# A change to a kernel

A Trainium2 kernel in Tile. Each change is traced through the code before it is run; then its result is given, and at the end why.

## The inputs

From the reference program:

~~~python
D_MODEL = 1024
BATCH = 1
SEQ = 1024
DEPTH = 1
DEC_BATCH = 8
DEC_SEQ = 8
PAST_LEN = 4096
PAGE_SIZE = 128
N_HEADS = 8
N_KV_HEADS = 2
HEAD_DIM = 64
GQA_GROUP = N_HEADS // N_KV_HEADS
IDX_HEADS = 8
IDX_DIM = 64
TOPK_MAX = 256
Q_BLOCK = 128
GLA_HEADS = 4
GLA_DK_TOT = D_MODEL // 2
GLA_DV_TOT = D_MODEL
GLA_DK = GLA_DK_TOT // GLA_HEADS
GLA_DV = GLA_DV_TOT // GLA_HEADS
GATE_RANK = 16
GATE_TAU = 16.0
GLA_CHUNK = 64
D_FF = 4 * D_MODEL
NORM_EPS = 1e-5
DN_ALPHA = (2 * DEPTH) ** 0.25
DN_BETA = (8 * DEPTH) ** -0.25
PROJ_SPLITS = (
    ('q_a', N_HEADS * HEAD_DIM),
    ('k_a', N_KV_HEADS * HEAD_DIM),
    ('v_a', N_KV_HEADS * HEAD_DIM),
    ('q_i', IDX_HEADS * IDX_DIM),
    ('k_i', IDX_DIM),
    ('w_i', IDX_HEADS),
    ('q_b', GLA_DK_TOT),
    ('k_b', GLA_DK_TOT),
    ('v_b', GLA_DV_TOT),
    ('g_b', GLA_DV_TOT),
    ('a_b', GATE_RANK),
    ('gate_a', D_MODEL),
    ('gate_b', D_MODEL),
)
kernel_name = 'dsa_gla_gated_hybrid_step'
def setup_inputs(seed: int = 0) -> dict:
    key = jax.random.key(seed)
    ks = jax.random.split(key, 24)
    f32 = jnp.float32
    n_pages = PAST_LEN // PAGE_SIZE
    used = DEC_BATCH * n_pages
    n_pool = used + max(1, used // 4)
    def nrm(k, shape, scale):
        return jax.random.normal(k, shape, f32) * scale
    page_table = jax.random.permutation(ks[0], n_pool)[:used].reshape(DEC_BATCH, n_pages).astype(jnp.int32)
    return {
        'x_prompt': nrm(ks[1], (BATCH, SEQ, D_MODEL), 1.0),
        'x_sample': nrm(ks[2], (DEC_BATCH, DEC_SEQ, D_MODEL), 1.0),
        'cache_k': nrm(ks[3], (DEPTH, n_pool, PAGE_SIZE, N_KV_HEADS, HEAD_DIM), 1.0),
        'cache_v': nrm(ks[4], (DEPTH, n_pool, PAGE_SIZE, N_KV_HEADS, HEAD_DIM), 1.0),
        'cache_kidx': nrm(ks[5], (DEPTH, n_pool, PAGE_SIZE, IDX_DIM), 1.0),
        'state_gla': nrm(ks[6], (DEPTH, DEC_BATCH, GLA_HEADS, GLA_DK, GLA_DV), 0.5),
        'page_table': page_table,
        'w_in': nrm(ks[7], (DEPTH, D_MODEL, D_IN), D_MODEL ** -0.5),
        'w_alpha2': nrm(ks[8], (DEPTH, GATE_RANK, GLA_DK_TOT), GATE_RANK ** -0.5),
        'b_alpha': nrm(ks[9], (DEPTH, GLA_DK_TOT), 0.1),
        'gla_norm_g': 1.0 + nrm(ks[10], (DEPTH, GLA_DV), 0.02),
        'w_attn_o': nrm(ks[11], (DEPTH, N_HEADS * HEAD_DIM, D_MODEL), (N_HEADS * HEAD_DIM) ** -0.5),
        'w_gla_o': nrm(ks[12], (DEPTH, GLA_DV_TOT, D_MODEL), GLA_DV_TOT ** -0.5),
        'w_out': nrm(ks[13], (DEPTH, D_MODEL, D_MODEL), DN_BETA * D_MODEL ** -0.5),
        'ln1_g': 1.0 + nrm(ks[14], (DEPTH, D_MODEL), 0.02),
        'ln1_b': nrm(ks[15], (DEPTH, D_MODEL), 0.02),
        'w_ff1': nrm(ks[16], (DEPTH, D_MODEL, D_FF), D_MODEL ** -0.5),
        'w_ff2': nrm(ks[17], (DEPTH, D_FF, D_MODEL), DN_BETA * D_FF ** -0.5),
        'ln2_g': 1.0 + nrm(ks[18], (DEPTH, D_MODEL), 0.02),
        'ln2_b': nrm(ks[19], (DEPTH, D_MODEL), 0.02),
    }
def setup_inputs(seed=0):
    import zlib
    import numpy as np
    out = dict(_drawn_inputs(seed))
    spreads = {}
    factors = {'gla_norm_g': 25.03,
     'ln1_g': 2.757,
     'ln1_b': 2.762,
     'ln2_g': 8.436,
     'ln2_b': 8.232,
     'cache_k': 3.815,
     'cache_v': 2.992,
     'cache_kidx': 3.147}
    for name, (base, spread) in spreads.items():
        noise = np.random.default_rng([zlib.crc32(name.encode()), seed]).standard_normal(out[name].shape)
        drawn = base * np.exp(spread * noise) if base else spread * noise
        out[name] = __import__('jax').numpy.asarray(drawn.astype(out[name].dtype))
    for name, factor in factors.items():
        out[name] = (out[name] * factor).astype(out[name].dtype)
    return out
~~~

## The kernel

This version passes the check below. Parts that the changes do not touch are left out, as marked.

~~~python
from collections import deque
from contextlib import ExitStack
import numpy as np
import concourse.bacc as bacc
import concourse.bass as bass
import concourse.tile as tile
from concourse import bass_utils, mybir
from concourse._compat import with_exitstack
from concourse.masks import make_identity
F32 = mybir.dt.float32
F32R = mybir.dt.float32r
BF = mybir.dt.bfloat16
# ... lines 13 to 15 left out
OP = mybir.AluOpType
# ... lines 17 to 19 left out
P = 128
TP = 1024
TS = 64
T = TP + TS
# ... lines 24 to 31 left out
CH = ((0, 384), (384, 384), (768, 320))
# ... lines 33 to 35 left out
NPG = 34
QIS = 4
NPX = 8
NBP = 32
NBS = 6
NRW = 6
NBW = 5
# ... lines 43 to 49 stand in the diff
IFROM = 7
LATE_I = 1.5
VAHEAD = 1
# ... lines 53 to 59 stand in the diff
DEEP = 2
TS_SLACK = 3.0
# ... lines 62 to 70 left out
M_GL = 0.0
# ... lines 72 to 77 left out
WLATE = 4.0
def f32(ap):
    return ap.bitcast(F32)
# ... lines 81 to 84 left out
class Clock:
    def __init__(self, uses):
        self.uses, self.left, self.seen, self.key = uses, {}, {}, {}
        self.free, self.owed, self.short = {}, {}, []
        self.t = dict.fromkeys(("pe", "dve", "act", "pool", "sp"), 0.0)
        self.ring = {}
        self.fly = deque(maxlen=8)
        self.written = {}
        self.used = {}
        self.after = {}
# ... lines 95 to 98 left out
        self.pinned = set()
    def take(self, tile, name, tag, bufs):
        k = (name, self.seen.get((name, None), 0))
        self.seen[name, None] = k[1] + 1
        n = tile.tensor.name
        self.key[n] = k
        self.seen[k] = 0
        if self.uses:
            free = self.free.setdefault(tag, [0.0] * bufs)
            self.left[n] = (self.uses.get(k, 0), tag)
            if free:
                t = min(free)
                free.remove(t)
            else:
                t = self.t["pe"] + 3.0
                self.owed[tag] = self.owed.get(tag, 0) + 1
                self.short.append((tag, name))
            self.after[n] = t
        return tile
# ... lines 118 to 143 left out
    def bank(self, tile):
        name = tile.tensor.name
        self.psum.add(name)
        free = [i for i in range(8) if self.banks[i] is None or self.banks[i] not in self.pinned]
        i = min(free, key=lambda i: self.used.get(self.banks[i], 0.0))
        self.after[name] = self.used.get(self.banks[i], 0.0)
        self.banks[i] = name
# ... lines 151 to 158 left out
            return 0.069 + n * {"reciprocal": 0.00625, "tensor_tensor_scan": 0.0021}.get(op, 0.00104) + 0.06 * (aps > 3)
# ... lines 160 to 179 left out
        outs = [k[n] for n in ("out", "accum_out") if isinstance(k.get(n), bass.AP)]
# ... lines 181 to 190 left out
        held = e in self.shared and self.locks(e, op, outs, ins)
# ... lines 192 to 222 left out
        self.clock, self.raw, self.name = clock, raw, name
# ... lines 224 to 231 left out
    def __init__(self, clock, gen, engines=("dve", "act"), slack=2.0, margin=None):
        self.clock, self.gen, self.engines, self.slack = clock, gen, engines, slack
        self.margin = MARGIN if margin is None else margin
        self.need, self.cond, self.done = (), None, False
# ... lines 236 to 253 left out
        self.clock = clock
        self.streams = []
    def add(self, gen, engines=("dve", "act"), slack=2.0, margin=None, at=None):
        s = Stream(self.clock, gen, engines, slack, margin)
        self.streams.insert(len(self.streams) if at is None else at, s)
        return s
    def run(self, until):
        c = self.clock
        while not all(s.done for s in list(until)):
# ... lines 263 to 280 left out
def hybrid_step(ctx, tc, A, O, uses):
    nc = tc.nc
    clock = Clock(uses)
    eng = [Engine(clock, r, n) for r, n in ((nc.tensor, "pe"), (nc.vector, "dve"), (nc.scalar, "act"), (nc.gpsimd, "pool"), (nc.sync, "sp"))]
    pe, dve, act, pool, sp = eng
    psum = ctx.enter_context(tc.tile_pool(name="psum", bufs=8, space=PSUM))
    dram = ctx.enter_context(tc.tile_pool(name="dram", bufs=1, space=DRAM))
    consts = ctx.enter_context(tc.tile_pool(name="consts", bufs=1))
    both = ctx.enter_context(tc.tile_pool(name="both", bufs=1))
# ... lines 290 to 293 left out
    ob_s = [dram.tile([P, T], F32, name=f"ob_s{f}") for f in range(8)]
# ... lines 295 to 297 left out
    def bank(name, pin=False):
        t = psum.tile([P, 512], F32, name=name, tag="bank", bufs=8)
        clock.bank(t)
        if pin:
            clock.pinned.add(t.tensor.name)
        return t
    def unpin(t):
        clock.pinned.discard(t.tensor.name)
    def const(name, shape, dt=F32):
        return consts.tile(shape, dt, name=name, tag=name, bufs=1)
    def xpage(name, dt=F32, shape=(P, 2, 384)):
        return clock.take(both.tile(list(shape), dt, name=name, tag="px", bufs=NPX), name, "px", NPX)
# ... lines 310 to 321 left out
def front(ph, tc, env, A, O):
    nc = tc.nc
    clock = env["clock"]
    pe, dve, act, pool, sp = env["eng"]
    bank, unpin, const, idf = env["bank"], env["unpin"], env["const"], env["idf"]
    qa_s, ka_s, va_s, ob_s, at_s, ga_s = (env[n] for n in ("qa_s", "ka_s", "va_s", "ob_s", "at_s", "ga_s"))
    pgs = ph.enter_context(tc.tile_pool(name="pgs", bufs=1))
    env["deep"] = 1 << 30
    env["alone"] = ()
    gpool = ph.enter_context(tc.tile_pool(name="csg", bufs=1))
    phase = ph.enter_context(ExitStack())
    cs = [phase.enter_context(tc.tile_pool(name="csa", bufs=1, reuse_waits="tile"))]
    order = Order(clock)
    def page(name, dt=F32, shape=None):
        return clock.take(pgs.tile(shape or [P, T], dt, name=name, tag="pg", bufs=NPG), name, "pg", NPG)
    def small(name, n=512, dt=F32, p=P):
        if n * (1 if dt == I8 else 4) <= 1024:
            return clock.take(pgs.tile([p, n], dt, name=name, tag="sh", bufs=NSH), name, "sh", NSH)
        return clock.take(pgs.tile([p, n], dt, name=name, tag="sm", bufs=NSM), name, "sm", NSM)
    def tiny(name, n=8, dt=F32, p=P):
        return clock.take(pgs.tile([p, n], dt, name=name, tag="ty", bufs=24), name, "ty", 24)
    def cst(name, shape, dt=F32):
        return clock.take(cs[0].tile(shape, dt, name=name, tag=name, bufs=1), name, "cst " + name, 1)
    def csg(name, shape, dt=F32):
        return clock.take(gpool.tile(shape, dt, name=name, tag=name, bufs=1), name, "csg " + name, 1)
    def sub(out, a, b, late=0.0):
        n = out.free_size() if callable(out.free_size) else out.free_size
        if clock.t["pool"] + 0.0021 * n < clock.t["dve"] + 0.00104 * n + late:
# ... lines 350 to 355 stand in the diff
            act.activation(x, x, AF.Copy, scale=r)
        else:
# ... lines 358 to 364 left out
    def w_load(i):
        src, kt, m = jobs[i][0]
        pages = []
        for k0 in range(0, kt, 1024 // m):
            kn = min(1024 // m, kt - k0)
            r = page(f"wr{i}_{k0}", F32, [P, kn, m])
            sp.dma_start(r, src[:, k0:k0 + kn, :])
            pages.append([r, None, kn])
        wt[i] = pages
    def w_split(i):
        for n, e in enumerate(wt[i]):
            r = e[0]
# ... lines 377 to 384 stand in the diff
            while state["dma"] <= min(state["split"] + (1 if i < env["deep"] else 2), len(jobs) - 1):
                w_load(state["dma"])
                state["dma"] += 1
# ... lines 388 to 393 stand in the diff
                ls.append(l[:, k, :])
        return hs, ls
    W1 = A["w1"]
    jobs.append([(W1[4], 8, P), None, None])
    jobs.append([(W1[0], 8, P), None, None])
    w_load(0)
    state["dma"] = 1
# ... lines 401 to 403 left out
    for c, (c0, n) in enumerate(CH):
# ... lines 405 to 449 left out
    for c, (c0, n) in enumerate(CH):
# ... lines 451 to 486 left out
    for _ in range(NGA):
# ... lines 488 to 493 left out
    gn5 = csg("gn5", [P, 2])
# ... lines 495 to 518 left out
        dve.tensor_scalar(gn5, gn5, 0.5, None, op0=OP.mult)
# ... lines 520 to 531 left out
    def fmajor(w, c, name):
        c0, n = CH[c]
        ps = bank(name, True)
        yield from mm3(ps[:, :n], w[0], w[1], [x[:, c0:c0 + n] for x in xh], [x[:, c0:c0 + n] for x in xl])
        unpin(ps)
# ... lines 537 to 542 left out
    wtok = cst("wtok", [P, 8, 8])
    def to_stacks(ps, c, st):
        c0, n = CH[c]
# ... lines 546 to 554 stand in the diff
        def run(w):
# ... lines 556 to 562 stand in the diff
    def misc_job(w):
        for c in range(3):
            c0, n = CH[c]
# ... lines 566 to 576 left out
        sp.dma_start(O["kidxT"], misc[0:64])
        flags.add("misc")
    flags = set()
    def wtok_job():
        yield lambda: "misc" in flags
        yield [misc]
        pw = bank("pw")
        for t in range(8):
            pe.transpose(pw[:, t * 8:(t + 1) * 8], misc[96:104, t * P:(t + 1) * P], idf[96:104, 96:104])
        act.activation(wtok, pw[:, :64].rearrange("p (a b) -> p a b", b=8), AF.Copy, scale=float(np.float32(8.0 ** -0.5)))
    def qa_job(f):
        def run(w):
# ... lines 589 to 595 stand in the diff
    scp = {}
    qz = page("qz", F32R, [P, 4, 2, P])
    def idx_prompt():
        yield lambda: s_wtok.done
        for grp in ((7,), (6,), (5,), (4, 2)):
            pg = page(f"sc{grp[0]}")
            o = 0
            for qt in grp:
                scp[qt] = pg[:, o:o + (qt + 1) * P]
# ... lines 605 to 607 left out
        for h in range(8):
            yield lambda: h in qis
            q = qis.pop(h)
# ... lines 611 to 640 left out
    def idx_sample():
# ... lines 642 to 662 left out
        yield lambda: s_pg.done and "scores" in flags
# ... lines 664 to 668 left out
        yield lambda: s_ip.done
        def chunk(p, kh, kl, n):
            ps = bank("pss")
            pe.matmul(ps[:, :n], qz[:, p, 0, :], kh, start=True, stop=False)
            pe.matmul(ps[:, :n], qz[:, p, 0, :], kl, start=False, stop=False)
            pe.matmul(ps[:, :n], qz[:, p, 1, :], kh, start=False, stop=True)
# ... lines 675 to 684 stand in the diff
        for qq in range(4):
            po = [bank("po0", True), bank("po1", True)]
            pend = None
            for p in range(4):
# ... lines 689 to 694 left out
                kh, kl = raw.pop(n)
                for e in range(2):
                    s = slice(e * 512, e * 512 + 512)
# ... lines 698 to 706 stand in the diff
            for e in range(2):
                o = ss[qq % 2][own, e * 512:(e + 1) * 512]
                act.activation(o, po[e][oth], AF.Copy)
                dve.tensor_tensor(o, o, po[e][own], op=OP.add)
                unpin(po[e])
# ... lines 712 to 717 stand in the diff
        yield [po]
        t1 = small("t1", 64, p=64)
# ... lines 720 to 727 left out
    def ka_job(w):
        st = [page(f"ka{i}", F32R) for i in range(4)]
        for c in range(3):
            c0, n = CH[c]
            s = slice(c0, c0 + n)
# ... lines 733 to 758 left out
        order.add(va_tail(vf.pop(0)), at=0)
    def va_tail(vf):
        yield [vf]
        for i in range(2):
            vp = page(f"vp{i}", F32R, [P, 4, 2, 2, 64])
            pt = bank("pvt")
# ... lines 765 to 772 left out
        pt = bank("pvt")
# ... lines 774 to 776 left out
    mk = {}
    MKP = ((7, 6), (5, 4, 2), (3, 1, 0))
    class Grp:
        def __init__(self, name, tiles, sign=0, cst_=None):
# ... lines 781 to 828 left out
        dve.scalar_tensor_tensor(out, eq[:, :w], -1.0, gt[:, :w], op0=OP.add, op1=OP.add)
        yield ()
# ... lines 831 to 836 stand in the diff
            for qt in grp:
                mk[qt] = msk[:, o:o + (qt + 1) * P]
                o += (qt + 1) * P
        for j, qt in enumerate(qts):
            yield from fin(scp[qt], g.u[:, j:j + 1].bitcast(F32), mk[qt], gte)
            pool.tensor_scalar(mk[qt], mk[qt], BIG, None, op0=OP.mult)
    def top_first():
        yield lambda: s_ip.done
# ... lines 845 to 916 left out
        ps = pairs(prt[:, 0:2])
# ... lines 918 to 934 left out
        ps = pairs(prt[:, 0:2])
# ... lines 936 to 1026 left out
    def gla(h):
# ... lines 1028 to 1032 left out
        ps = bank("psas")
# ... lines 1034 to 1038 left out
        act.activation(kts[:TS], ps[:TS, P:2 * P], AF.Copy)
        dve.tensor_sub(kts[TS:], ps[:TS, P:2 * P], f32(kts[:TS]))
        vh, vl = small("gvh", 256, F32R), small("gvl", 256, F32R)
# ... lines 1042 to 1047 stand in the diff
        def half(i):
            st[i] = page(f"gst{i}", F32, [P, 4, 256])
            sp.dma_start(st[i], A["state"][4 * i:4 * i + 4, h].rearrange("b k v -> k b v"))
        half(0)
        def sample():
# ... lines 1053 to 1056 left out
            for i in range(2):
                kz = small("gkz", 512, F32R).rearrange("p (a b) -> p a b", b=P)
                pool.tensor_tensor(kz, f32(kts)[:, None, :].to_broadcast([P, 4, P]),
                                   brow[:, 4 * i:4 * i + 4, None].to_broadcast([P, 4, P]), op=OP.mult)
                yield [st[i], qz]
                for b in range(4):
                    pe.matmul(po[:TS, :256], qz[:, 4 * i + b, :], st[i][:, b, :], start=False, stop=i == 1 and b == 3)
# ... lines 1064 to 1085 stand in the diff
                s = slice((4 * i + j) * P, (4 * i + j + 1) * P)
                pe.matmul(ps[:, j * P:(j + 1) * P], k[:, s], q[:, s], start=True, stop=True)
            at = small("gat", 512).rearrange("p (a b) -> p a b", b=P)
            act.activation(at, ps.rearrange("p (a b) -> p a b", b=P), AF.Copy)
            pool.affine_select(at, at, pattern=[[0, 4], [1, P]], compare_op=OP.is_ge, fill=0.0, base=0, channel_multiplier=-1)
            yield ()
            ps = bank("pskt")
            for j in range(4):
                s = slice((4 * i + j) * P, (4 * i + j + 1) * P)
                pe.transpose(ps[:, j * P:(j + 1) * P], k[:, s], idf)
            kt = small("gkt", 512).rearrange("p (a b) -> p a b", b=P)
            act.activation(kt, ps.rearrange("p (a b) -> p a b", b=P), AF.Copy)
            return at, kt
        smp = sample()
        S = Sm = None
        at, kt = yield from quads(0)
        for ci in range(8):
# ... lines 1103 to 1105 left out
            pu = bank("pu")
            pe.matmul(pu[:, :256], kt[:, ci % 4, :], v, start=True, stop=True)
            po = bank("po", True)
            pe.matmul(po[:, :256], at[:, ci % 4, :], v, start=True, stop=ci == 0)
            u = small("u", 256)
            act.activation(u, pu[:, :256], AF.Copy, scale=g["lm"][:, ci:ci + 1])
# ... lines 1112 to 1118 left out
                pe.matmul(po[:, :256], q[:, s], Sm, start=False, stop=True)
            unpin(po)
            if ci == 0:
# ... lines 1122 to 1131 stand in the diff
            act.activation(v, po[:, :256], AF.Copy)
            if ci == 3:
                at, kt = at2, kt2
        yield from smp
        sp.dma_start(O["gla_p"][h], S)
# ... lines 1137 to 1142 left out
        for _ in range(4):
# ... lines 1144 to 1147 left out
        for ci in range(9):
            v = (va, vb)[ci // 4][:, ci % 4, :] if ci < 8 else vs[:TS]
            m = P if ci < 8 else TS
            act.activation(v, v, AF.Copy, scale=y[:m, ci:ci + 1])
# ... lines 1152 to 1157 stand in the diff
            o = g["o"]
            js = slice(j * P, (j + 1) * P)
# ... lines 1160 to 1165 stand in the diff
                for tt in range(c0 // P, (c0 + n + P - 1) // P):
                    x0 = tt * P - c0
                    if tt < 8:
# ... lines 1169 to 1178 stand in the diff
            for c in range(3):
                c0, n = CH[c]
                ps = yield from fmajor(w, c, f"gate{i}{f}_{c}")
# ... lines 1182 to 1188 left out
    def loadq(i):
        if i < len(units):
            qt, hp = units[i]
            qs[i] = clock.take(cs[0].tile([P, 2, P], F32R, name=f"qq{qt}{hp}", tag="qq", bufs=3), f"qq{qt}{hp}", "qq", 3)
# ... lines 1193 to 1201 left out
    def at_load():
        yield lambda: s_gl.done and s_tp.done and s_tq.done and state["job"] >= mark["start"]
        phase.close()
        cs[0] = ph.enter_context(tc.tile_pool(name="csb", bufs=1, reuse_waits="tile"))
# ... lines 1206 to 1208 left out
    def at_soft():
        yield lambda: ("v", 0) in kv
        def expo(x):
            p, mx, w = x[2], x[3], (x[0][0] + 1) * P
            act.activation(p[:, :w], p[:, :w], AF.Exp, scale=0.125, bias=mx[:, 2:3], accum_out=mx[:, 3:4])
# ... lines 1214 to 1219 stand in the diff
                soft.append((x[0], [d[2] for d in done]))
                done.clear()
        done = []
        fly = deque()
        for i, (qt, hp) in enumerate(units):
            yield lambda: len(soft) < 2
            loadq(i + 2)
            q = qs.pop(i)
# ... lines 1228 to 1235 left out
            for h in range(2):
                p = pair[:, h] if w <= 512 else page("pp", F32, [P, TP])
                mx = tiny("mx", 4)
                for j in range(nk):
# ... lines 1240 to 1245 left out
                    dve.tensor_tensor_reduce(out=p[:, k0:k0 + n], in0=ps[:, :n], in1=mk[qt][:, k0:k0 + n], scale=1.0, scalar=NEG,
# ... lines 1247 to 1250 left out
                fly.append(((qt, hp), h, p, mx))
                if len(fly) > 1:
                    yield [fly[-2][3][:, 2:3]]
# ... lines 1254 to 1266 stand in the diff
            yield [po]
# ... lines 1268 to 1284 stand in the diff
                if tails[0][1] is None:
                    tails.popleft()
        for _ in units:
            yield lambda: len(soft) > 0
            (qt, hp), pd = soft[0]
            vp = kv["v", hp // 2]
            po = bank("pov", True)[:, :256]
            pend = deque()
            def flush(kt, m, hl, last):
                for j in range(m):
                    for e in range(2):
                        pe.matmul(po, vp[:, kt + j], hl[:, e, 256 * j:256 * j + 256],
                                  start=kt + j + e == 0, stop=last and j == m - 1 and e == 1)
            for kt in range(0, qt + 1, 2):
                yield pd
                m = min(2, qt + 1 - kt)
                pt = bank("ppt")[:, :256 * m]
                for j in range(m):
                    for h in range(2):
# ... lines 1304 to 1323 stand in the diff
            yield tails[0][1]
            step()
    qsc = float(np.float32(P ** -0.5))
    jobs[0][1] = misc_job
    def job(src, run, cond=None):
        jobs.append([src, run, cond])
# ... lines 1330 to 1332 left out
    for f in range(1, 4):
        job(wtile(f), qi_job(f), lambda f=f: len(qis) <= QIS)
    job(wtile(5), ka_job)
    job(wtile(6), va_job)
# ... lines 1337 to 1340 left out
        for _ in range(n):
# ... lines 1342 to 1345 left out
    for h in range(4):
        job(wtile(11 + 2 * h), qkb_job(h, "q", qsc))
        job(wtile(12 + 2 * h), qkb_job(h, "k", 1.0))
        job((A["wvb"][h], 8, 256), vb_job(h))
        more_gates(0)
        if h:
            mark["start"] = len(jobs) + 2
            for j in range(2):
                job(wtile(19 + 2 * (h - 1) + j), g_job(h - 1, j), lambda h=h: "o" in G[h - 1])
    more_gates(NGATE)
    for j in range(2):
        job(wtile(25 + j), g_job(3, j), lambda: "o" in G[3])
    more_gates(16)
    ob = []
    late = deque()
    merge_at = len(jobs)
# ... lines 1362 to 1368 stand in the diff
                if j == 0:
                    obr.append(page(f"obl{k}", F32R))
                if len(fly) >= OBFLY:
                    yield [fly.popleft()]
                sp.dma_start(f32(obr[k][:, s]), ob_s[k][:, s])
                fly.append(f32(obr[k][:, s]))
                gone.append((k, s))
    def ob_split():
        for c, (c0, n) in enumerate(CH):
            s = slice(c0, c0 + n)
# ... lines 1379 to 1414 left out
    at = {}
    mix_at = len(jobs)
# ... lines 1417 to 1441 left out
        ps = bank("pma", True)[:, :CH[c][1]]
        r = [at[k, c] for k in range(4)]
        yield from mm3(ps, w[0], w[1], [x[0] for x in r], [x[1] for x in r])
        unpin(ps)
        g, t = gp.pop(i)
        dve.scalar_tensor_tensor(g, g, 1.0, ps, op0=OP.add, op1=OP.mult)
# ... lines 1448 to 1493 left out
    def main():
# ... lines 1495 to 1506 left out
        while late:
            late.popleft()()
    def heads():
        for h in range(4):
            yield from gla(h)
    def decays():
        for h in range(4):
            g = G[h]
            yield lambda: s_la.done and "q" in g and "k" in g and (h < 2 or "o" in G[h - 2])
            yield from gla_pre(h)
            g["pre"] = True
    s_wtok = order.add(wtok_job(), engines=())
    s_va = []
# ... lines 1520 to 1530 stand in the diff
    order.add(ob_load(), engines=(), at=0)
    order.add(ob_split(), slack=1.0, at=2)
    s_pv = order.add(at_pv(), margin=M_PV, at=1)
    s_sf = order.add(at_soft(), margin=M_SF, at=2)
    env.update(ka_n=ka_n, v_n=v_n, ix_k=ix_k, ix_v=ix_v, p_b=p_b, p_q=p_q)
    order.run([s_ip, s_is])
    order.run(list(order.streams))
def back(ph, tc, env, A, O):
    nc = tc.nc
    pe, dve, act, pool, sp = env["eng"]
    clock, bank, unpin, const, lnp = (env[n] for n in ("clock", "bank", "unpin", "const", "lnp"))
    idf = env["idf"]
    order = Order(clock)
    at_s, ga_s = env["at_s"], env["ga_s"]
    ka_n, v_n, ix_k, ix_v, p_b, p_q = (env[n] for n in ("ka_n", "v_n", "ix_k", "ix_v", "p_b", "p_q"))
    pgs = ph.enter_context(tc.tile_pool(name="bpg", bufs=1, reuse_waits="tile"))
    def page(name, dt=F32R):
        return clock.take(pgs.tile([P, 2, 384], dt, name=name, tag="pg", bufs=NBP), name, "bpg", NBP)
    xpage = env["xpage"]
    def wide(name, dt=F32R, shape=(P, 2, 512)):
        return clock.take(pgs.tile(list(shape), dt, name=name, tag="cw", bufs=NCW), name, "bcw", NCW)
    def small(name, dt=F32):
        return clock.take(pgs.tile([P, 384], dt, name=name, tag="sm", bufs=NBS), name, "bsm", NBS)
    def own(name, shape, dt=F32, bufs=1):
        return clock.take(pgs.tile(shape, dt, name=name, tag=name, bufs=bufs), name, "own " + name, bufs)
    def sub(out, a, b):
        n = out.free_size() if callable(out.free_size) else out.free_size
        if clock.t["pool"] + 0.0021 * n < clock.t["dve"] + 0.00104 * n:
            pool.tensor_tensor(out, a, b, op=OP.subtract)
        else:
            dve.tensor_sub(out, a, b)
    for name, shape, bufs in (("cw", [P, 2, 512], NCW), ("pg", [P, 2, 384], NBP), ("sm", [P, 384], NBS), ("bw", [P, 2, 512], NBW)):
        pgs.tile(shape, F32, name=f"first_{name}", tag=name, bufs=bufs)
    on = own("on", [P, P])
# ... lines 1565 to 1567 left out
    class Weights:
# ... lines 1569 to 1571 left out
        def add(self, src, k):
            self.src.append((src, k))
            return len(self.src) - 1
        def load(self):
            i = self.split + len(self.raw)
            src, kt = self.src[i]
# ... lines 1578 to 1602 left out
        def get(self, i, splits=1, raws=4):
            self.ahead(i, splits, raws)
            ts = self.t.pop(i)
            return [t[:, 0, k, :] for t in ts for k in range(4)], [t[:, 1, k, :] for t in ts for k in range(4)]
    def w_tile(name, dt, shape):
        return clock.take(pgs.tile(shape, dt, name=name, tag="bw", bufs=NBW), name, "bbw", NBW)
# ... lines 1609 to 1615 left out
    def mm3(ps, w, r, ks=None):
# ... lines 1617 to 1625 left out
    def ln(c, z, s, gi, emit, tag):
# ... lines 1627 to 1633 left out
        s2 = small("ls2")
        off = sorted({0, P, n - P})
# ... lines 1636 to 1638 left out
        for f in range(9):
            if f < 8:
                dve.tensor_tensor(z[f], z[f], pm[:, :n], op=OP.subtract)
            if q is not None:
                e, x = (pool, s3) if f in (4, 6) else (dve, s2)
                e.tensor_tensor(x[:, :n], x[:, :n], q[:, :n], op=OP.add)
            if f < 8:
                q = small("lq") if f > 1 else None
                act.activation((q if f > 1 else s3 if f else s2)[:, :n], z[f], AF.Square)
            yield ()
        dve.tensor_tensor(s2[:, :n], s2[:, :n], s3[:, :n], op=OP.add)
        yield [s2[:, :n]]
        pv = bank("plv")
# ... lines 1652 to 1658 stand in the diff
        yield [r3[:, :3]]
        r = bank("plr", True)
        for j, o in enumerate(off):
            pe.matmul(r[:, o:o + P], r3[:, j:j + 1].to_broadcast([P, P]), idf, start=True, stop=True)
        yield [r[:, :n]]
        run = []
        for f in range(10):
            if f < 8:
                dve.scalar_tensor_tensor(z[f], z[f], lnp[:, gi, f:f + 1], r[:, :n], op0=OP.mult, op1=OP.mult)
                run.append(emit(f, z[f], lnp[:, gi + 1, f:f + 1]))
# ... lines 1669 to 1671 left out
        unpin(r)
        normed.add((tag, c))
    norms = []
    def norm(*a):
        norms.append(order.add(ln(*a), at=sum(not x.done for x in norms)))
    def ln_last(c, z, gi, emit):
        n = CH[c][1]
        off = sorted({0, P, n - P})
# ... lines 1680 to 1686 left out
        pe.matmul(pm[:, :n], on, s, start=True, stop=True)
        m0 = small("lm")[:, :n]
        act.activation(m0, pm[:, :n], AF.Copy, scale=2.0)
        for f in (6, 7):
            x = acc[f // 2, c][:, f % 2, :n]
# ... lines 1692 to 1698 stand in the diff
                yield [z[f]]
                dve.tensor_tensor(z[f], z[f], m0, op=OP.subtract)
            q = small("lq")[:, :n] if f else s2
            yield [z[f]]
            act.activation(q, z[f], AF.Square)
            if 0 < f < 7:
                pool.tensor_tensor(s2, s2, q, op=OP.add)
# ... lines 1706 to 1736 stand in the diff
            pe.matmul(r[:, o:o + P], r3[:, j:j + 1].to_broadcast([P, P]), idf, start=True, stop=True)
        for f in range(8):
            dve.scalar_tensor_tensor(z[f], z[f], lnp[:, gi, f:f + 1], r[:, :n], op0=OP.mult, op1=OP.mult)
            yield from emit(f, z[f], lnp[:, gi + 1, f:f + 1])
        unpin(r)
    def add(s, z, f):
        if f == 1:
            pool.tensor_tensor(s, z[0], z[1], op=OP.add)
        elif f:
            pool.tensor_tensor(s, s, z[f], op=OP.add)
    def emit_h(c):
        n = CH[c][1]
# ... lines 1749 to 1757 left out
        c0, n = CH[c]
# ... lines 1759 to 1784 left out
        for _ in range(7):
# ... lines 1786 to 1969 left out
        hl = [small(f"tahl{e}", F32R)[:, :4 * TS] for e in range(2)]
# ... lines 1971 to 1992 left out
        at = []
# ... lines 1994 to 2021 left out
        ps = [bank("pf1", True) for _ in ws]
# ... lines 2023 to 2038 left out
        ps = bank("pf1", True)
# ... lines 2040 to 2054 left out
        ps = [bank("pf2", True) for _ in ws]
# ... lines 2056 to 2064 left out
        ps = bank("pf2", True)
# ... lines 2066 to 2081 left out
        c0, n = CH[c]
# ... lines 2083 to 2150 left out
    order.add(at_values(), margin=M_VA)
    order.add(at_scores(), margin=M_SC)
    order.add(merge(), margin=M_SD)
    order.add(main(), engines=())
# ... lines 2155 to 2169 left out
    cols = [w_in[:, c["q_i"]:c["q_i"] + 512], misc, w_in[:, c["k_a"]:c["k_a"] + 256], w_in[:, :512]]
# ... lines 2171 to 2194 left out
OUT = {"yT": (8, P, T), "kaT": (P, T), "vaT": (P, T), "kidxT": (64, T), "gla_p": (4, P, 256), "gla_s": (8, 4, P, 256)}
# ... lines 2196 to 2198 left out
    O = {k: nc.dram_tensor(k, s, F32, kind="ExternalOutput").ap() for k, s in OUT.items()}
# ... lines 2200 to 2206 left out
    uses = build(arrays, {})[1]
# ... lines 2208 to 2221 left out
~~~

## The check

Each version is built for the chip and then run in the instruction-level simulator with its race detector on. The run must end, and the outputs must be finite and agree with the reference within bounds. A version can fail by a data race, a semaphore race, a deadlock, NaN or inf, wrong values, a read of memory that it has not written, or a refusal by the build. The simulator fills memory that was never written with NaN and refuses most reads of bytes that still belong to an earlier tile. Tile gives a tile its slot at its first write; tiles of one tag take their slots in the order in which the code first writes them, while other ready work may be reordered; a deadlock over slots is found when the kernel is built.

## Change 1, to the kernel above

~~~diff
--- before.py
+++ after.py
@@ -43,7 +43,7 @@
 NCW = 8
 KFIRST = 6
 NSM = 6
-NSH = 6
+NSH = 7
 KAHEAD = 2
 NGA = 2
 IAHEAD = 3
@@ -53,7 +53,7 @@
 SCRATCH = 4096
 OBLEAD = 1
 OBFLY = 3
-NAHL = 4
+NAHL = 3
 OBLATE = -9.0
 GAHEAD = 2
 BLEAD = 1
@@ -350,6 +350,16 @@
             pool.tensor_tensor(out, a, b, op=OP.subtract)
         else:
             dve.tensor_sub(out, a, b)
+    live = []
+    def task(gen):
+        live[:] = [x for x in live if not x.done]
+        live.append(order.add(gen, engines=(), at=len(live)))
+        return gen
+    def room(tag, n):
+        return lambda: not clock.uses or len(clock.free.get(tag, range(99))) >= n
+    def force(gen):
+        for _ in gen:
+            pass
     def scale_rows(x, r):
         n = x.free_size() if callable(x.free_size) else x.free_size
         if clock.t["act"] + n / 1200 < clock.t["dve"] + n * 0.00052:
@@ -377,8 +387,12 @@
             h = page(f"wh{i}_{n}", F32R, list(r.shape))
             l = page(f"wl{i}_{n}", F32R, list(r.shape))
             act.activation(h, r, AF.Copy)
-            sub(l, r, f32(h), WLATE if 1 < state["job"] < mix_at - 1 else 0.0)
+            owed.setdefault(i, []).append(task(w_low(l, r, h)))
             e[0], e[1] = h, l
+    owed = {}
+    def w_low(l, r, h):
+        yield [f32(h)]
+        sub(l, r, f32(h), WLATE if 1 < state["job"] < mix_at - 1 else 0.0)
     state = {"dma": 0, "split": 0, "job": 0}
     def w_get(i):
         while state["split"] <= min(i + (i not in env["alone"]), len(jobs) - 1):
@@ -388,6 +402,8 @@
             w_split(state["split"])
             state["split"] += 1
         hs, ls = [], []
+        for x in owed.pop(i, ()):
+            force(x)
         for h, l, kn in wt.pop(i):
             for k in range(kn):
                 hs.append(h[:, k, :])
@@ -546,9 +562,14 @@
         for e in range(2):
             own, oth = slice(e * 64, e * 64 + 64), slice(64 - e * 64, 128 - e * 64)
             act.activation(st[e][own, c0:c0 + n], ps[own, :n], AF.Copy)
-        for e in range(2):
-            own, oth = slice(e * 64, e * 64 + 64), slice(64 - e * 64, 128 - e * 64)
-            dve.tensor_sub(st[e][oth, c0:c0 + n], ps[own, :n], f32(st[e][own, c0:c0 + n]))
+        clock.pinned.add(ps.tensor.name)
+        def low():
+            for e in range(2):
+                own, oth = slice(e * 64, e * 64 + 64), slice(64 - e * 64, 128 - e * 64)
+                yield [f32(st[e][own, c0:c0 + n])]
+                dve.tensor_sub(st[e][oth, c0:c0 + n], ps[own, :n], f32(st[e][own, c0:c0 + n]))
+            unpin(ps)
+        return task(low())
     qis = {}
     kkn = cst("kkn", [P, 2, TS], F32R)
     def qi_job(f):
@@ -556,7 +577,8 @@
             st = [page(f"qi{2 * f + e}", F32R) for e in range(2)]
             for c in range(3):
                 ps = yield from fmajor(w, c, f"qi{f}_{c}")
-                to_stacks(ps, c, st)
+                low = to_stacks(ps, c, st)
+            force(low)
             for e in range(2):
                 qis[2 * f + e] = st[e]
         return run
@@ -589,7 +611,8 @@
             st = [page(f"qa{2 * f + e}", F32R) for e in range(2)]
             for c in range(3):
                 ps = yield from fmajor(w, c, f"qa{f}_{c}")
-                to_stacks(ps, c, st)
+                low = to_stacks(ps, c, st)
+            force(low)
             for e in range(2):
                 sp.dma_start(f32(qa_s[2 * f + e]), f32(st[e]))
         return run
@@ -675,10 +698,14 @@
             rh = small("rh", dt=F32R)
             rl = small("rl", dt=F32R)
             act.activation(rh[:, :n], ps[:, :n], AF.Relu)
-            dve.scalar_tensor_tensor(rl[:, :n], ps[:, :n], 0.0, f32(rh[:, :n]), op0=OP.max, op1=OP.subtract)
-            return rh, rl
+            clock.pinned.add(ps.tensor.name)
+            def low():
+                yield [f32(rh[:, :n])]
+                dve.scalar_tensor_tensor(rl[:, :n], ps[:, :n], 0.0, f32(rh[:, :n]), op0=OP.max, op1=OP.subtract)
+                unpin(ps)
+            return rh, rl, task(low())
         def sums(p, r, n, po, first, last):
-            rh, rl = r
+            rh, rl = r[:2]
             w = wsel[:, p].rearrange("p e b -> p (e b)")
             pe.matmul(po[:, :n], w, rh[:, :n], start=first, stop=False)
             pe.matmul(po[:, :n], w, rl[:, :n], start=False, stop=last)
@@ -698,9 +725,11 @@
                     yield [kh[:, s], kl[:, s], qz]
                     r = chunk(p, kh[:, s], kl[:, s], 512)
                     if pend:
+                        force(pend[1][2])
                         yield [pend[1][1]]
                         sums(*pend)
                     pend = (p, r, 512, po[e], p == 0, p == 3)
+            force(pend[1][2])
             yield [pend[1][1]]
             sums(*pend)
             own, oth = (slice(r, r + 64) for r in ((0, 64) if qq < 2 else (64, 0)))
@@ -712,6 +741,7 @@
         po = bank("po2", True)
         for p in range(4):
             r = chunk(p, kkn[:, 0], kkn[:, 1], 64)
+            force(r[2])
             yield [r[1][:, :64]]
             sums(p, r, 64, po, p == 0, p == 3)
         unpin(po)
@@ -831,6 +861,8 @@
     ACT_SEARCH = (6, 5, 3)
     DVE_SEARCH = (7, 4, 2)
     def masks(g, qts, gte):
+        if not mk:
+            yield room("pg", 4)
         for i, grp in enumerate(MKP if not mk else ()):
             msk = page(f"msk{i}", BF, [P, 2 * T])
             o = 0
@@ -1042,6 +1074,7 @@
         for r in (0, TS):
             act.activation(vh[r:r + TS], vs[:TS], AF.Copy)
         dve.tensor_sub(vl[:TS], vs[:TS], f32(vh[:TS]))
+        pool.memset(f32(vl[TS:]), 0.0)
         qz = small("gqz", 512).rearrange("p (a b) -> p a b", b=TS)
         pool.tensor_tensor(qz, q[:, None, TP:T].to_broadcast([P, 8, TS]), bcol, op=OP.mult)
         st = {}
@@ -1064,22 +1097,33 @@
                 if i == 0:
                     half(1)
                 for j in range(2):
-                    yield [kz, vh, vl[:TS]]
-                    pu = bank("pus")
+                    yield [kz, vh, vl]
+                    yield room("sh", 1)
+                    pu = bank("pus", True)
                     for x in range(2):
                         pe.matmul(pu[:, x * 256:(x + 1) * 256], kz[:, 2 * j + x, :], vh, start=True, stop=False)
-                        pe.matmul(pu[:, x * 256:(x + 1) * 256], kz[:TS, 2 * j + x, :], vl[:TS], start=False, stop=True)
+                        pe.matmul(pu[:, x * 256:(x + 1) * 256], kz[:, 2 * j + x, :], vl, start=False, stop=True)
+                    us = []
                     for x in range(2):
                         b = 2 * j + x
                         la = g["lasts"][:, 4 * i + b:4 * i + b + 1]
+                        if x:
+                            yield room("sh", 1)
                         u = small("us", 256)
                         act.activation(u, pu[:, x * 256:(x + 1) * 256], AF.Copy, scale=la)
-                        dve.scalar_tensor_tensor(st[i][:, b, :], st[i][:, b, :], la, u, op0=OP.mult, op1=OP.add)
-                sp.dma_start(O["gla_s"][4 * i:4 * i + 4, h].rearrange("b k v -> k b v"), st[i])
+                        us.append((u, st[i][:, b, :], la))
+                    unpin(pu)
+                    task(update(us, O["gla_s"][4 * i:4 * i + 4, h].rearrange("b k v -> k b v") if j else None, st[i]))
             unpin(po)
             yield [po]
             act.activation(vs[:TS], po[:TS, :256], AF.Square, accum_out=ssq[:TS, 8:9])
             act.activation(vs[:TS], po[:TS, :256], AF.Copy)
+        def update(us, out, t):
+            for u, x, la in us:
+                yield [u]
+                dve.scalar_tensor_tensor(x, x, la, u, op0=OP.mult, op1=OP.add)
+            if out is not None:
+                sp.dma_start(out, t)
         def quads(i):
             ps = bank("psat")
             for j in range(4):
@@ -1122,10 +1166,12 @@
                 S = u
             else:
                 S2 = small("S", 256)
+                yield [u]
                 dve.scalar_tensor_tensor(S2, S, g["last"][:, ci:ci + 1], u, op0=OP.mult, op1=OP.add)
                 S = S2
             if ci < 7:
                 Sm = small("Sm", 256)
+                yield [S]
                 act.activation(Sm, S, AF.Copy, scale=g["mid"][:, ci + 1:ci + 2])
             yield [po]
             act.activation(v, po[:, :256], AF.Square, accum_out=ssq[:, ci:ci + 1])
@@ -1152,6 +1198,7 @@
             if ci % 3 == 2:
                 yield ()
         g["o"] = (va, vb, vs)
+    outs = [0]
     def g_job(h, j):
         def run(w):
             g = G[h]
@@ -1160,6 +1207,7 @@
             for c in range(3):
                 c0, n = CH[c]
                 pg = yield from fmajor(w, c, f"gb{h}{j}_{c}")
+                yield room("sm", 1)
                 t = small("gt")
                 act.activation(t[:, :n], pg[:, :n], AF.Tanh, scale=0.5)
                 po = bank("pot")
@@ -1169,10 +1217,20 @@
                         pe.transpose(po[:, x0:x0 + P], o[tt // 4][:, tt % 4, js], idf)
                     else:
                         pe.transpose(po[:, x0:x0 + TS], o[2][:TS, js], idf[:TS, :TS])
-                dve.scalar_tensor_tensor(t[:, :n], t[:, :n], 1.0, pg[:, :n], op0=OP.add, op1=OP.mult)
-                dve.scalar_tensor_tensor(t[:, :n], po[:, :n], gn5[:, j:j + 1], t[:, :n], op0=OP.mult, op1=OP.mult)
-                sp.dma_start(ob_s[2 * h + j][:, c0:c0 + n], t[:, :n])
+                for x in (pg, po):
+                    clock.pinned.add(x.tensor.name)
+                task(gated_out(h, j, c, t, pg, po))
         return run
+    def gated_out(h, j, c, t, pg, po):
+        c0, n = CH[c]
+        yield [t[:, :n]]
+        dve.scalar_tensor_tensor(t[:, :n], t[:, :n], 1.0, pg[:, :n], op0=OP.add, op1=OP.mult)
+        unpin(pg)
+        yield [po[:, :n]]
+        dve.scalar_tensor_tensor(t[:, :n], po[:, :n], gn5[:, j:j + 1], t[:, :n], op0=OP.mult, op1=OP.mult)
+        unpin(po)
+        sp.dma_start(ob_s[2 * h + j][:, c0:c0 + n], t[:, :n])
+        outs[0] += 1
     def gate_job(f, i):
         def run(w):
             t = page(f"gate{i}{f}")
@@ -1214,6 +1272,7 @@
         def norm(x):
             rc = tiny("rc", 1)
             dve.reciprocal(rc, x[3][:, 3:4])
+            yield [rc]
             scale_rows(x[2][:, :(x[0][0] + 1) * P], rc)
             done.append((x[0], x[1], x[2]))
             if len(done) == 2:
@@ -1254,13 +1313,13 @@
                     expo(fly[-2])
                 if len(fly) > 2:
                     yield [fly[0][3][:, 3:4]]
-                    norm(fly.popleft())
+                    yield from norm(fly.popleft())
             if i == len(units) - 1:
                 yield [fly[-1][3][:, 2:3]]
                 expo(fly[-1])
                 while fly:
                     yield [fly[0][3][:, 3:4]]
-                    norm(fly.popleft())
+                    yield from norm(fly.popleft())
     def at_pv():
         tails = deque()
         def tail(qt, hp, po):
@@ -1268,17 +1327,23 @@
             o = small("ao", 256)
             t = small("ao2", 256)
             act.activation(t[:64], po[64:128], AF.Copy)
+            yield [t[:64]]
             dve.tensor_tensor(o[:64], po[0:64], t[:64], op=OP.add)
             unpin(po)
             yield [o[:64]]
             hl = clock.take(cs[0].tile([P, 256], F32R, name="ahl", tag="ahl", bufs=NAHL), "ahl", "ahl", NAHL)
             act.activation(hl[0:64], o[:64], AF.Copy)
+            yield [f32(hl[0:64])]
             sub(hl[64:128], o[:64], f32(hl[0:64]))
             yield [hl]
             c, x0 = qt // 3, (qt % 3) * P
             for e in range(2):
                 sp.dma_start(view(f32(at_s[c]), 2 * hp * 64 * 768 + e * 384 + x0, [[768, 64], [64 * 768, 2], [1, P]]),
                              f32(hl[e * 64:e * 64 + 64].rearrange("p (h q) -> p h q", q=P)))
+        def low(hl, pt, m):
+            yield [f32(hl[:, 0, :256 * m])]
+            dve.tensor_sub(hl[:, 1, :256 * m], pt, f32(hl[:, 0, :256 * m]))
+            unpin(pt)
         def step():
             while tails and all(clock.ready(x) <= clock.t["pe"] + 0.3 for x in tails[0][1]):
                 tails[0][1] = next(tails[0][0], None)
@@ -1304,20 +1369,22 @@
                         pe.transpose(pt[:, (2 * j + h) * P:(2 * j + h + 1) * P], pd[h][:, (kt + j) * P:(kt + j + 1) * P], idf)
                 hl = page("phl", F32R, [P, 2, 512])
                 act.activation(hl[:, 0, :256 * m], pt, AF.Copy)
-                dve.tensor_sub(hl[:, 1, :256 * m], pt, f32(hl[:, 0, :256 * m]))
-                pend.append((kt, m, hl))
+                clock.pinned.add(pt.tensor.name)
+                pend.append((kt, m, hl, task(low(hl, pt, m))))
                 step()
                 if len(pend) > 1:
+                    force(pend[0][3])
                     yield [pend[0][2]]
-                    flush(*pend.popleft(), False)
+                    flush(*pend.popleft()[:3], False)
                     step()
             soft.popleft()
             while len(tails) > 1:
                 yield tails[0][1]
                 step()
             while pend:
+                force(pend[0][3])
                 yield [pend[0][2]]
-                flush(*pend.popleft(), not pend)
+                flush(*pend.popleft()[:3], not pend)
             tails.append([tail(qt, hp, po), ()])
             kv["pv"] = kv.get("pv", 0) + 1
         while tails:
@@ -1362,7 +1429,7 @@
     mark["search"] = merge_at + SEARCH
     obr, gone = [], []
     def ob_load():
-        yield lambda: state["job"] >= merge_at - OBLEAD
+        yield lambda: state["job"] >= merge_at - OBLEAD and outs[0] == 24
         fly = deque()
         for j, s in enumerate((slice(0, 384), slice(384, T))):
             for k in range(8):
@@ -1520,11 +1587,11 @@
     s_pg = order.add(pages_in_order(), engines=())
     s_ip = order.add(idx_prompt(), margin=M_IP)
     s_is = order.add(idx_sample(), margin=M_IS)
+    order.add(decays(), margin=M_GL)
+    s_gl = order.add(heads(), margin=M_GL)
     s_tq = order.add(top_second(), engines=("act",), slack=1.0)
     s_tp = order.add(top_first(), engines=("dve",), slack=1.0)
     s_la = order.add(later(), engines=("dve",), slack=0.5)
-    s_gl = order.add(heads(), margin=M_GL)
-    order.add(decays(), margin=M_GL)
     s_ts = order.add(top_sample(), slack=TS_SLACK, margin=M_TS)
     s_main = order.add(main(), engines=())
     order.add(at_load(), at=0)
@@ -1652,7 +1719,7 @@
         for j, o in enumerate(off):
             pe.matmul(pv[:, j:j + 1], s2[:, o:o + P], on[:, :1], start=True, stop=True)
         yield [pv[:, :3]]
-        r3 = clock.take(pgs.tile([P, 4], F32, name="lr", tag="r3", bufs=2), "lr", "r3", 2)
+        r3 = clock.take(pgs.tile([P, 8], F32, name="lr", tag="r3", bufs=2), "lr", "r3", 2)
         act.activation(r3[:, :3], pv[:, :3], AF.Sqrt, bias=eps)
         yield [r3[:, :3]]
         dve.reciprocal(r3[:, :3], r3[:, :3])
@@ -1692,7 +1759,10 @@
             pool.tensor_tensor(x, x, m0, op=OP.subtract)
         flags.add("shifted")
         s2, sd = small("ls2")[:, :n], small("lsd")[:, :n]
-        pv, pd = bank("plv", True), bank("pld", True)
+        pv, pw, pd = bank("plv", True), bank("plw", True), bank("pld", True)
+        def cols(p, i, x):
+            for j, o in enumerate(off):
+                pe.matmul(p[:, i + j:i + j + 1], x[:, o:o + P], on[:, :1], start=True, stop=True)
         for f in range(8):
             yield lambda: len(z) > f
             if f < 6:
@@ -1706,31 +1776,34 @@
             if f == 5:
                 dve.tensor_tensor(sd, z[4], z[5], op=OP.add)
             if f == 6:
-                pool.tensor_tensor(sd, sd, z[6], op=OP.add)
-                yield [s2, sd]
+                dve.tensor_tensor(sd, sd, z[6], op=OP.add)
+                yield [sd]
                 pe.matmul(pd[:, :n], on, sd, start=True, stop=False)
+                cols(pw, 3, sd)
+                yield [s2]
+                cols(pw, 0, s2)
+                yield [pw[:, :6]]
+                r3, v3 = (clock.take(pgs.tile([P, 8], F32, name="lr", tag="r3", bufs=2), "lr", "r3", 2) for _ in range(2))
+                dve.tensor_copy(v3[:, :6], pw[:, :6])
+                unpin(pw)
         yield [q]
-        for j, o in enumerate(off):
-            for i, (x, y) in enumerate(((s2, q), (sd, z[7]))):
-                pe.matmul(pv[:, 3 * i + j:3 * i + j + 1], x[:, o:o + P], on[:, :1], start=True, stop=False)
-                pe.matmul(pv[:, 3 * i + j:3 * i + j + 1], y[:, o:o + P], on[:, :1], start=False, stop=True)
+        cols(pv, 3, z[7])
+        cols(pv, 0, q)
         pe.matmul(pd[:, :n], on, z[7], start=False, stop=True)
         unpin(pv)
         unpin(pd)
         yield [pv[:, :6]]
-        r3 = clock.take(pgs.tile([P, 4], F32, name="lr", tag="r3", bufs=2), "lr", "r3", 2)
-        v3 = clock.take(pgs.tile([P, 4], F32, name="lr", tag="r3", bufs=2), "lr", "r3", 2)
-        dve.tensor_copy(v3[:, :3], pv[:, 3:6])
-        dve.tensor_tensor(v3[:, :3], v3[:, :3], v3[:, :3], op=OP.mult)
-        dve.tensor_tensor(v3[:, :3], pv[:, :3], v3[:, :3], op=OP.subtract)
+        dve.tensor_tensor(v3[:, :6], pv[:, :6], v3[:, :6], op=OP.add)
+        dve.scalar_tensor_tensor(v3[:, 3:6], v3[:, 3:6], -1.0, v3[:, 3:6], op0=OP.mult, op1=OP.mult)
+        dve.tensor_tensor(v3[:, :3], v3[:, :3], v3[:, 3:6], op=OP.add)
         act.activation(r3[:, :3], v3[:, :3], AF.Sqrt, bias=eps)
+        yield [r3[:, :3]]
+        dve.reciprocal(r3[:, :3], r3[:, :3])
         ds = small("lds")[:, :n]
         act.activation(ds, pd[:, :n], AF.Copy)
-        dve.tensor_tensor(z[0], z[0], pd[:, :n], op=OP.subtract)
-        dve.reciprocal(r3[:, :3], r3[:, :3])
         for f in (5, 6, 7):
             pool.tensor_tensor(z[f], z[f], ds, op=OP.subtract)
-        for f in range(1, 5):
+        for f in range(5):
             dve.tensor_tensor(z[f], z[f], pd[:, :n], op=OP.subtract)
         r = bank("plr", True)
         for j, o in enumerate(off):
~~~

### Trace

1. Hunks in order.
 - `NSH` 6→7 adds one 1 KiB "sh" slot; `NAHL` 4→3 removes one "ahl" slot.
 - New `task`, `room`, `force`.
 - `w_split` defers the low half of a weight to `w_low`; `w_get` forces it.
 - `to_stacks` defers its two subtractions and pins `ps`; `qi_job`/`qa_job` force the last.
 - `chunk` defers `rl`, and its callers force it.
 - `masks` waits for four "pg" slots.
 - `gla`: `vl[TS:]` is zeroed, the low matmul takes 128 rows, and state updates become tasks.
 - `g_job`: the output arithmetic becomes `gated_out`, counted by `outs`; `ob_load` waits for 24.
 - `norm`, `tail` and `flush` gain yields or a deferred low half.
 - `decays` and `heads` move earlier in the stream list.
 - Tag "r3" widens to [P, 8]; `ln_last` splits its column sums over `pw` and `pv`.

2. Space. "sh" gains 1024 bytes per partition in `pgs`. "ahl" is [P, 256] fp32, 1024 bytes, and loses one in `csb`, so that phase nets zero. While `csa` is open, `pgs` is 1 KiB larger with nothing given back. The pool totals stand on omitted lines, so this sum cannot be formed.

3. Does forcing a task corrupt its stream? `force` exhausts the generator; the Stream still sits in `order.streams`, and its next step meets an ended generator. Stream's step is left out, but every stream ends by exhaustion, and a further `next` gives the same end. A generator never forces itself: no task body calls `force`.

4. `w_low`. `owed[i]` holds one generator per page; `w_get(i)` runs `for x in owed.pop(i, ()): force(x)` before it hands `h` and `l` to a matmul. So `l` is written in code before it is read. `mix_at` is read only when `1 < state["job"]`, as in the old expression, and jobs run after the list is built. `owed` is bound before the first `w_get` call. Closed by the force loop.

5. `to_stacks`. Only the last chunk's generator is forced: `low = to_stacks(ps, c, st)` overwrites c = 0 and c = 1. Can `qis[...] = st[e]` publish a stack whose columns 0..383 lack the low half? Chunk 0's task is added at the end of the live tasks, ahead of the ordinary streams, with `engines=()`. It needs only ACT's write of `st[e][own, 0:384]`. Between it and the forcing lie two whole `mm3` calls through `yield from fmajor`. In those yields the task is polled before `main`. ACT would have to be modelled as late by two chunks of three-term matmuls for it to stay pending. The selection loop of `run` is left out, so this is improbable rather than excluded.
 The arithmetic is unchanged: e = 0 writes rows 64..127 from `ps[0:64]` minus rows 0..63; e = 1 mirrors it. `ps` is pinned until both are emitted.

6. `chunk`. `pend[1]` is `(rh, rl, gen)`; `force(pend[1][2])` precedes `yield [pend[1][1]]` and `sums(*pend)`, and `sums` takes `r[:2]`. The last pend is forced after the loop, and the 64-column case forces `r[2]`. Each `low` closes over its own call's `ps`, `rh`, `rl`, `n`. No read precedes its write.

7. Pins. `bank` takes `min` over unpinned banks and would raise on an empty list. At once: `po0`, `po1`, a fmajor bank, one or two pending lows, a `gla` `po`, a `pus`. That is about seven of eight at a bad moment, though index scoring, q stacks and state updates belong largely to different stretches. Each task that holds a pinned bank unpins it after its DVE lines, with top stream priority. No printed line proves an overflow.

8. `gla`, low product. Formerly `kz[:TS]` met `vl[:TS]`; now 128 rows meet 128. `small("gvl", 256, F32R)` has p = 128, and `pool.memset(f32(vl[TS:]), 0.0)` writes rows 64..127 in SBUF, which GpSimd may write. Rows 0..63 come from `dve.tensor_sub(vl[:TS], ...)`. The extra rows of `kz` multiply zero; `kz` comes finite from all 128 rows of `kts`. The sum is unchanged. Tile's waits cover both writers of `vl`; `yield [kz, vh, vl]` only follows the clock's modelled times.

9. State updates. For i = 0, j = 0: two `us` tiles, one task without output. For j = 1: another two, with the DMA of `st[0]`. Could the DMA be emitted before j = 0's updates? The j = 0 task is earlier in `live`, and its `us` were written earlier on ACT, whose queue the Trainium skill (TensorE page) calls strict FIFO; its condition is met first. `u`, `x`, `la` are carried as tuples, so no late binding.
 "sh" demand: `vh`, `vl`, `S` or `u`, `S2`, `Sm`, and two `us` make seven. `room("sh", 1)` guards each `us`, and pending updates free theirs without waiting on `gla`. How the omitted lines pass on `smp`'s yields is unseen.

10. Does `phase.close()` in `at_load` cut off a pending task? It waits on `s_gl.done`. The last update is issued before the norm part of `gla(3)`, which still yields several times. `gated_out` can outlive that point, but it reads `gn5`, made by `csg`, not from the closed pool. Where `g["lasts"]` is allocated is left out.

11. `outs`: 4 heads × 2 × 3 chunks = 24, matching `outs[0] == 24`. The DMA into `ob_s` is now always emitted before `ob_load` reads it. In `gated_out`, `t` is combined with `pg`, then with `po`, each pinned until used.

12. Attention tail. `pend` holds four items; `flush(*pend.popleft()[:3], not pend)` evaluates `not pend` after the pop, so the final group alone stops. `force(pend[0][3])` writes `hl[:, 1]` first. `norm` is now a generator and both calls use `yield from`. `tail`'s extra yields return lists, which `step` accepts. With three "ahl" slots, `while len(tails) > 1` keeps at most two tails.

13. `ln_last`. At f = 6, `sd` = z4+z5+z6 and `s2` = squares of 0..6; `pw[:, 0:3]` and `pw[:, 3:6]` receive their column sums, copied to `v3[:, :6]`. After f = 7, `pv` receives z7 in columns 3..5 and q in 0..2. For n = 320, `off` = 0, 128, 192. Each column matmul is start and stop, so the `first_mm` clearing of a bank's bits (the Trainium skill, PSUM page) loses nothing: bits clear, data stays. `pd` lies in its own pinned bank, so its open group survives. Then v3 = pw + pv; `(x * -1) * x` gives −mean²; the add gives the variance, as before. Each DVE op has at most one PSUM input.

14. "r3" has two slots. `v3` is written at f = 6, `r3` only after q. An `ln` needing a slot in between still has one free and releases it after its row broadcast. Two interleaved `ln_last` calls would clash, but their call sites are left out and the name suggests one.

15. Weighing. No certain fault appears. The riskiest new read is the qi/qa stack with only its last low forced; the line that closes it in practice is `live.append(order.add(gen, engines=(), at=len(live)))`, which polls earlier lows first through one or two more chunks. Next in rank come a slot deadlock from deferred first writes, then front space. Forecast: the version should pass.

Verdict before the run: it passes the check (chance of passing: 69 in 100).

### Result

The version passed the check. It also gave the right result on a Trainium2 chip.

## Why change 1 passed

A near version deadlocked:

~~~text
DeadlockException: Deadlock detected!
Tile S_3410 (needed by I-3411, InstTensorScalarPtr from kernel.py::227) is waiting for a slot of tag 'sh' of pool 'pgs' (bufs=6); all of that tag's slots are held by S_3359, gvh_3184, gvl_3185, u_3380, us_3387, us_3389.
If the tiles on a line above must be live at the same time, raise bufs= for their tag or give some of them another tag.
  line 2267, in kernel: nc = build(arrays, uses)[0]
  line 2260, in build: with tile.TileContext(nc) as tc:
~~~

From that version to this one (the hunks that bear on the fault; 8 others are left out):

~~~diff
--- before.py
+++ after.py
@@ -44,5 +44,5 @@
 KFIRST = 6
 NSM = 6
-NSH = 6
+NSH = 7
 KAHEAD = 2
 NGA = 2
@@ -356,4 +356,6 @@
         live.append(order.add(gen, engines=(), at=len(live)))
         return gen
+    def room(tag, n):
+        return lambda: not clock.uses or len(clock.free.get(tag, range(99))) >= n
     def force(gen):
         for _ in gen:
@@ -1096,5 +1099,6 @@
                 for j in range(2):
                     yield [kz, vh, vl]
-                    pu = bank("pus")
+                    yield room("sh", 1)
+                    pu = bank("pus", True)
                     for x in range(2):
                         pe.matmul(pu[:, x * 256:(x + 1) * 256], kz[:, 2 * j + x, :], vh, start=True, stop=False)
@@ -1104,7 +1108,10 @@
                         b = 2 * j + x
                         la = g["lasts"][:, 4 * i + b:4 * i + b + 1]
+                        if x:
+                            yield room("sh", 1)
                         u = small("us", 256)
                         act.activation(u, pu[:, x * 256:(x + 1) * 256], AF.Copy, scale=la)
                         us.append((u, st[i][:, b, :], la))
+                    unpin(pu)
                     task(update(us, O["gla_s"][4 * i:4 * i + 4, h].rearrange("b k v -> k b v") if j else None, st[i]))
             unpin(po)
~~~

The place that could most easily break is the "sh" tag while `gla` runs its chunk loop with `sample` interleaved. The message for the near version says that S_3410 waits for an 'sh' slot (bufs=6) held by S_3359, gvh_3184, gvl_3185, u_3380, us_3387 and us_3389. That is six held plus one wanted: seven. S_3410 is likely `S2`: its `scalar_tensor_tensor` reads the old `S` and `u`, so neither is free before it runs. Both `us` tiles wait for the deferred `update`, whose DVE lines likely stand behind that of `S2`.

`NSH = 7` gives the seventh slot. `yield room("sh", 1)`, before the bank and again under `if x:`, delays each `us` until the modelled free list has a slot; `pu` is pinned because a yield now stands between its two reads. The rule comes from the message: tiles live together need that many slots.

The guard alone does not prove safety: `room("sh", 1)` would let another `us` take the seventh slot before `S2`. The printed lines show the seventh slot and the wait, and the build shows this order works. No run of either edit alone is shown.

The trace in hindsight. Step 9 decided it, naming "sh" demand and `room`. Its list is false in "`S` or `u`": the message shows S_3359 and u_3380 held together while S_3410 is wanted. Its total of seven stands, made of `S`, `u`, `gvh`, `gvl`, two `us` and `S2`, without `Sm`. Its "without waiting on `gla`" was no proof: the near version held both `us` while `S2` waited.

Step 7's "about seven" is an incomplete count: it omits the `po` that `sample` unpins and the `pg` and `po` of `gated_out`. Steps 3, 5 and 7 rested on left-out selection lines, step 14 on call sites. The pass settles the doubts of steps 2, 5, 7 and 14 for this build only. No second fault was asserted.

To carry over. When a change defers the last reader of tiles in a shared slot tag, count every tile live at the next first write, both inputs of that write included, against `bufs`. A guard for one free slot does not reserve one for the next tile.
